# A change to a kernel

A Trainium2 kernel in raw Bass. Each change is traced through the code before it is run; then its result is given, and at the end why.

## The inputs

From the reference program:

~~~python
D_MODEL = 1024
BATCH = 1
SEQ = 512
DEPTH = 2
GRID_W = 64
CTX_LEN = 256
EPS = 1e-6
CONV_DIM = 512
CONV_WIDTH = 31
MLSTM_HEADS = 4
MLSTM_QK = 64
MLSTM_V = 128
MLSTM_CHUNK = 64
AB_SIZES = (CONV_DIM, CONV_DIM, MLSTM_HEADS * MLSTM_QK, MLSTM_HEADS * MLSTM_QK,
            MLSTM_HEADS * MLSTM_V, MLSTM_HEADS * MLSTM_V, 4 * MLSTM_HEADS)
AB_IN = sum(AB_SIZES)
AB_OUT = CONV_DIM + MLSTM_HEADS * MLSTM_V
MLA_HEADS = 16
MLA_Q_LORA = 512
MLA_KV_LORA = 256
MLA_NOPE = 64
MLA_ROPE = 32
MLA_V = 64
MLA_QK = MLA_NOPE + MLA_ROPE
MLA_IN = MLA_Q_LORA + MLA_KV_LORA + MLA_ROPE
ROPE_BASE = 10000.0
ATTN_BLOCK = 128
FFN_DIM = 2816
FFN_CONV_WIDTH = 3
DA_HEADS = 4
DA_HEAD_DIM = 64
DA_V_DIM = 2 * DA_HEAD_DIM
DA_QK = 2 * DA_HEADS * DA_HEAD_DIM
DA_WIDTH = DA_HEADS * DA_V_DIM
DIL_GROUPS = ((128, 1), (512, 4), (2048, 16))
DB_HEADS = 8
DB_HEAD_DIM = 64
DB_WIDTH = DB_HEADS * DB_HEAD_DIM
N_BRANCH = 2
FFN_HIDDEN = -(-8 * D_MODEL // (3 * 256)) * 256
Q_BLOCK = 128
def setup_inputs(seed=0):
    out = dict(first_inputs(seed))
    for name, value in second_inputs(seed + 1).items():
        if name != "x":
            out[name + "_2"] = value
    return out
def setup_inputs(seed=0):
    import zlib
    import numpy as np
    out = dict(_drawn_inputs(seed))
    spreads = {}
    factors = {'ab_ln_b': 4.162,
     'mla_q_norm': 8.0,
     'mla_q_gain': 8.0,
     'mla_k_gain': 8.0,
     'ffn_conv_b': 4.343}
    for name, (base, spread) in spreads.items():
        noise = np.random.default_rng([zlib.crc32(name.encode()), seed]).standard_normal(out[name].shape)
        drawn = base * np.exp(spread * noise) if base else spread * noise
        out[name] = jnp.asarray(drawn.astype(out[name].dtype))
    for name, factor in factors.items():
        out[name] = (out[name] * factor).astype(out[name].dtype)
    return out
~~~

## The kernel

This version passes the check below. Parts that the changes do not touch are left out, as marked.

~~~python
from contextlib import ExitStack
import concourse.bass as bass
import numpy as np
from concourse import mybir
F32 = mybir.dt.float32
F32R = mybir.dt.float32r
ACT = mybir.ActivationFunctionType
ALU = mybir.AluOpType
AX_X = mybir.AxisListType.X
P = 128
D = 1024
KD = D // P
T, C = 512, 256
TC = T + C
SLOTS = 3
LN_EXP = "natural_log_exp_and_others"
EPS = 1e-6
# ... lines 18 to 22 left out
HEADS_A, NOPE, ROPE = 16, 64, 32
QK_A = NOPE + ROPE
# ... lines 25 to 60 left out
G_MLA = [_take(7), _take(3)]
G_HEADS = _take(HEADS_A * 6 // KD)
# ... lines 63 to 94 left out
def program(nc, stream, ada, xT, cT, cond, lam, pcol, cmat, trope, brope, bmask, out):
    with ExitStack() as ctx:
# ... lines 97 to 102 left out
        with nc.sbuf_tensor("under", [P, 4, KD * T], F32) as under:
# ... lines 104 to 124 left out
        pB2 = ctx.enter_context(nc.psum_tensor("pB2", [P, 512], F32))
        bank = [pB[:, 0:512], pB[:, 512:1024], pB2[:, :]]
# ... lines 127 to 145 left out
        def col(name, i=0, parts=slice(0, P)):
            return pc[parts, _cols[name] + i:_cols[name] + i + 1]
# ... lines 148 to 159 left out
        rope_in = sem("rope_in")
# ... lines 161 to 163 left out
        chunk_done = sem("chunk_done")
# ... lines 165 to 172 left out
        nt_ready, nhi_ready, nlo_ready = sem("nt_ready"), sem("nhi_ready"), sem("nlo_ready")
# ... lines 174 to 211 left out
        def wt(s, kt, c0=0, c1=P):
# ... lines 213 to 215 left out
        def rows(hi, lo, width, kt, c0, c1, base=0):
# ... lines 217 to 227 left out
        def pe_first_chunks(pe, g, count, ready, src, width, n, kts=KD):
            for e in range(count):
                pe_wait_chunk(pe, g + e)
            for kt in range(kts):
                pe.wait_ge(*ready(kt))
# ... lines 233 to 237 left out
        def act_hi_part(act, g):
            if not (isinstance(g, Lin) and g.a) and v(g) >= G_ALL:
                return
            s = g % SLOTS
            act.wait_ge(raw_full[s], v((g // SLOTS + 1) * 16))
            act.wait_ge(chunk_done, v(g + 1))
            act.activation(w_hi[:, s, :], w_raw[:, s, :], ACT.Copy).then_inc(hi_ready, 1)
        def done(g):
            return v(g + (1 + SLOTS))
        def ev(g):
            return evac[g % SLOTS], v(g // SLOTS + 2)
        H, B = (h_hi, h_lo), (b_hi, b_lo)
        XH, XB = (xh_hi, xh_lo), (xb_hi, xb_lo)
        ctx_bank = [pT[:, 0:C], pT[:, 512:512 + C], pO[:, 0:C]]
        def act_square(act, name, kt, src, n, ready=None):
            c = NORMS.index(name)
            base = N_BASE[c]
            if ready is not None:
                act.wait_ge(*ready)
            if base + kt >= 2:
                act.wait_ge(sq_used, base + kt - 1)
            act.activation(sq[:, kt % 2, 0:n], src(kt), ACT.Square).then_inc(sq_ready, 1)
        def act_strip_square(act, name, kt, src, n, ready):
            base = N_BASE[NORMS.index(name)]
            act.wait_ge(*ready)
            act.wait_ge(sq_used, base + (4 if kt >= 4 else 0))
            act.activation(sq_strip[kt % 4][:, 0:n], src(kt), ACT.Square).then_inc(sq_ready, 1)
# ... lines 265 to 269 left out
        def act_root(act, name, n, eps=EPS):
            c = NORMS.index(name)
            kts, base = N_KT[c], N_BASE[c]
            act.wait_ge(sq_used, base + kts)
            if c:
                act.wait_ge(nt_ready, base)
            act.activation(rt[:, 0:n], pS[:, 0:n], ACT.Ln, bias=eps, scale=1.0 / (kts * P)).then_inc(rt_ready, 1)
            act.wait_ge(rt_ready, c + 1)
            act.activation(rstd[:, 0:n], rt[:, 0:n], ACT.Exp, scale=-0.5).then_inc(rstd_ready, 1)
        def act_high(act, name, kt, n, width, shift, dst):
            act.wait_ge(nt_ready, N_BASE[NORMS.index(name)] + kt + 1)
            o = dst[2] + kt * width
            if shift is None:
                act.activation(dst[0][:, o:o + n], nt[:, kt % 3, 0:n], ACT.Copy).then_inc(nhi_ready, 1)
            else:
                act.activation(dst[0][:, o:o + n], nt[:, kt % 3, 0:n], ACT.Identity, bias=shift(kt)).then_inc(nhi_ready, 1)
# ... lines 286 to 299 left out
        def dve_norm_tile(dve, name, kt, src, n, width, gain, shift, dst):
            c = NORMS.index(name)
            kts = N_KT[c]
            if kt == 0:
                dve.wait_ge(rstd_ready, c + 1)
                if N_OUT[c]:
                    dve.wait_ge(nlo_ready, N_OUT[c])
            if kt < kts:
                if kt >= 3:
                    dve.wait_ge(nlo_ready, N_OUT[c] + kt - 2)
                dve.scalar_tensor_tensor(nt[:, kt % 3, 0:n], src(kt), gain(kt), rstd[:, 0:n], ALU.mult, ALU.mult
                                         ).then_inc(nt_ready, 1)
            if kt >= 1:
# ... lines 313 to 316 left out
                if shift is None:
                    dve.tensor_tensor(lo, nt[:, k % 3, 0:n], hi.bitcast(F32), ALU.subtract).then_inc(nlo_ready, 1)
                else:
                    dve.scalar_tensor_tensor(lo, nt[:, k % 3, 0:n], shift(k), hi.bitcast(F32), ALU.add, ALU.subtract
                                             ).then_inc(nlo_ready, 1)
        def dve_norm(dve, name, src, n, width, gain, shift=None, dst=None):
            for kt in range(N_KT[NORMS.index(name)] + 1):
                dve_norm_tile(dve, name, kt, src, n, width, gain, shift, dst)
# ... lines 325 to 330 left out
        def pe_norm(pe, name, n):
            for kt in range(N_KT[NORMS.index(name)]):
                pe_square_sum(pe, name, kt, n)
# ... lines 334 to 349 left out
        def norm_done(name):
            c = NORMS.index(name)
            return N_OUT[c] + N_KT[c]
# ... lines 353 to 418 left out
        kr = [view(6144 + i * 3 * T, 3, T) for i in range(2)]
# ... lines 420 to 427 left out
        cq, ckv = view(0, 4, T), view(2048, 2, TC)
# ... lines 429 to 435 left out
        def pe_out(pe, g0, src, width, n, kts=KD, ready=None):
# ... lines 437 to 459 left out
        def act_out(act, g0, made=2):
# ... lines 461 to 513 left out
        def act_joint_ffn(act):
            for p, (j0, nj) in enumerate(PIECES):
# ... lines 516 to 518 left out
                def body(j, made=False):
# ... lines 520 to 531 left out
                    act.wait_ge(*ev(g + 1))
# ... lines 533 to 540 left out
        def dve_joint_ffn(dve):
            for p, (j0, nj) in enumerate(PIECES):
# ... lines 543 to 545 left out
                def body(j):
# ... lines 547 to 550 left out
                    dve.wait_ge(*ev(g))
# ... lines 552 to 608 left out
        def act_ffn(act, call, n, conv, post=None):
            for p, (j0, nj) in enumerate(PIECES):
# ... lines 611 to 613 left out
                def body(j, made=False):
# ... lines 615 to 625 left out
                    else:
                        act.wait_ge(*ev(g))
                        act.activation(cbuf[:, s, 0:n], cbuf[:, s, 0:n], ACT.Silu).then_inc(gelu_ready, 1)
                        act_hi_part(act, g + 3)
                    act.wait_ge(*ev(g + 1))
# ... lines 631 to 641 left out
        def dve_ffn(dve, call, n, conv, layer, out_body, last_body=None):
            for p, (j0, nj) in enumerate(PIECES):
# ... lines 644 to 646 left out
                def body(j):
# ... lines 648 to 650 left out
                    if conv:
                        w = [dcol("ffn_w", j + (layer * 3 + i) * F_TILES) for i in range(3)]
                        dve.wait_ge(*ev(g))
# ... lines 654 to 716 left out
        def pe_gates(pe, i):
            if i == 1:
                pe.wait_ge(*ev(G_QKVO[0]))
                pe.wait_ge(*ev(G_QKVO[1]))
# ... lines 721 to 875 left out
        def act_conv_out(act, x):
            s, j = CONVS[x]
            act.wait_ge(conv_sum, x + 1)
            act.activation(u_at(s)(j), pB[:, x % 2 * 512:x % 2 * 512 + NTOK[s]], ACT.Identity, bias=col("conv_b", j)).then_inc(conv_out, 1)
# ... lines 880 to 905 left out
        def act_ln_root(act, s):
# ... lines 907 to 910 left out
            for kt in range(CT):
                act.wait_ge(centred, s * CT + kt + 1)
                act.wait_ge(sq_used, base + kt - 1)
                act.activation(sq_ln[kt % 2][:, 0:n], u_at(s)(kt), ACT.Square).then_inc(sq_ready, 1)
# ... lines 915 to 919 left out
        def act_ln_silu(act, s):
            base = N_BASE[NORMS.index(LN[s])]
            for kt in range(CT):
                act.wait_ge(nt_ready, base + kt + 1)
                act.activation(u_at(s)(kt), u_at(s)(kt), ACT.Silu, scale=col("ln_g", kt), bias=col("ln_b", kt)).then_inc(ln_silu, 1)
# ... lines 925 to 937 left out
        def dve_ln_low(dve, s, kt, dst, width):
# ... lines 939 to 941 left out
            dve.tensor_tensor(dst[1][:, o], u_at(s)(kt), dst[0][:, o].bitcast(F32), ALU.subtract).then_inc(nlo_ready, 1)
# ... lines 943 to 1026 left out
        def pe_mlstm(pe):
            pe.wait_ge(padded, 1)
            pe.wait_ge(ncm_ready, 1)
            for i in range(10, 13):
                pe.wait_ge(*ev(G_QKVO[1] + i))
# ... lines 1032 to 1057 left out
        def pe_about(pe):
# ... lines 1059 to 1062 left out
            for kt in range(KD):
                if kt == CT:
                    pe_item(pe, ("F", HEADS_M - 1))
                if kt < CT:
                    pe.wait_ge(nlo_ready, N_OUT[NORMS.index("ln_lat")] + kt + 1)
# ... lines 1068 to 1079 left out
        def act_bias_rows(act, q):
# ... lines 1081 to 1083 left out
            act.activation(nbig[q % 2], half_of("N", q)[:, 0:TC], ACT.Copy).then_inc(ml_nb, 1)
# ... lines 1085 to 1108 left out
        def act_head_high(act, h):
            act.wait_ge(hs_val, h + 1)
            o = CT + h
            act.activation(h_hi[:, o * T:o * T + T], hflat[h % 2][:, C:TC], ACT.Copy).then_inc(hs_hi, 1)
            act.activation(b_hi[:, o * C:o * C + C], hflat[h % 2][:, 0:C], ACT.Copy).then_inc(hs_hi, 1)
        def act_mlstm(act):
# ... lines 1115 to 1139 left out
            for kt in range(CT):
                act_ln_high(act, 0, kt, H, T)
# ... lines 1142 to 1163 left out
                last = dve.scalar_tensor_tensor(pk, half_of("S", m)[:, a * P:b * P], QK_M ** -0.5, pk, ALU.mult, ALU.mult)
# ... lines 1165 to 1190 left out
        def dve_head_value(dve, h):
            dve.wait_ge(hs_turned, h + 1)
            dve.scalar_tensor_tensor(hflat[h % 2], half_of("F", h)[:, 0:TC], col("head_gain", h), sig_o[:, h, :], ALU.mult, ALU.mult
                                     ).then_inc(hs_val, 1)
        def dve_head_low(dve, h):
            o = CT + h
            dve.wait_ge(hs_hi, 2 * h + 1)
            dve.tensor_tensor(h_lo[:, o * T:o * T + T], hflat[h % 2][:, C:TC], h_hi[:, o * T:o * T + T].bitcast(F32), ALU.subtract).then_inc(hs_lo, 1)
            dve.wait_ge(hs_hi, 2 * h + 2)
            dve.tensor_tensor(b_lo[:, o * C:o * C + C], hflat[h % 2][:, 0:C], b_hi[:, o * C:o * C + C].bitcast(F32), ALU.subtract).then_inc(hs_lo, 1)
        def dve_mlstm(dve, link):
# ... lines 1202 to 1229 left out
            for kt in range(2):
                dve_ln_low(dve, 0, kt, H, T)
            dve_head_scale(dve, HEADS_M - 1)
            for kt in range(2, CT):
                dve_ln_low(dve, 0, kt, H, T)
# ... lines 1235 to 1238 left out
        SRC = ((H, T), (B, C))
        def pe_glu(pe, s, first=0):
            items(pe, 2 * CT - first, SLOTS, lambda m: pe_chunk(pe, m + G_GLU[s], *SRC[s], NTOK[s]), first)
        def pe_qkvo(pe, s):
            src, width = SRC[s]
            for i in range(13):
                pe_chunk(pe, G_QKVO[s] + i, src, width, NTOK[s])
                if 5 < i <= 9:
                    k = s * HEADS_M + i - 6
                    pe.wait_ge(*ev(G_QKVO[s] + i - 1))
# ... lines 1249 to 1256 left out
        def act_glu(act, s):
            n = NTOK[s]
            act.wait_ge(nlo_ready, norm_done("mix_ctx"))
            for j in range(CT):
                g = G_GLU[s] + 2 * j
                act_hi_part(act, g + 2)
                act.wait_ge(chunk_done, done(g))
                if s * CT + j >= 3:
                    gp = g - 6 if j >= 3 else G_GLU[0] + 2 * (CT + j - 3)
                    act.wait_ge(*ev(gp + 1))
                act.activation(sig_g[(s * CT + j) % 3][:, 0:n], bank[g % SLOTS][:, 0:n], ACT.Sigmoid).then_inc(evac[g % SLOTS], 1)
                act_hi_part(act, g + 3)
        def dve_glu(dve, s):
            n = NTOK[s]
            for j in range(CT):
# ... lines 1272 to 1274 left out
                dve.wait_ge(*ev(g))
# ... lines 1276 to 1278 left out
        def act_qkvo(act, s):
            n, c0 = NTOK[s], SEQ0[s]
            for i in range(13):
                g = G_QKVO[s] + i
                act_hi_part(act, g + 2)
                act.wait_ge(chunk_done, done(g))
                b = bank[g % SLOTS][:, 0:n]
                if i == 0:
                    act.activation(grow[:, c0:c0 + n], b[0:40, :], ACT.Identity, bias=col("gate_row", 0, slice(0, 40))).then_inc(evac[g % SLOTS], 1)
# ... lines 1288 to 1308 left out
        kraw = [view(4608, TC), hsum[:, :, :].rearrange("p a b -> p (a b)")]
        qf, kf = view(5376, 4, T), view(7424, 4, TC)
        va = view(10496, 6, 4 * 64)
        hsq_q = [under[:, b, 6 * T:7 * T] for b in range(2)]
        hsq_l = [under[:, b, 3 * T:4 * T] for b in range(2)]
        hsq_c = [view(3072 + b * C, C) for b in range(2)]
# ... lines 1315 to 1317 left out
        def o_place(p):
            return B if p < PAIRS_A // 2 else H
        score = (pS, pB)
        turn_bank = (bank[2], pO[:, :])
        SCALE_A = QK_A ** -0.5
# ... lines 1323 to 1329 left out
        kr_sq, kr_step, max_ready, scores_seen = sem("kr_sq"), sem("kr_step"), sem("max_ready"), sem("scores_seen")
        def turns_beside(p):
            a, b, g = 2 * p + 2, 2 * p + 3, p // 2
            if p + 1 == PAIRS_A:
                return [[] for _ in range(8)]
            if p % 2:
                return [[("K", a)], [("C", p + 1)], [("SQ", a), ("SK", a)], [("SC", p + 1), ("Q", b)], [("K", b)], [("SQ", b)],
                        [("SK", b)], []]
            return [[("K", a)], [("C", p + 1), ("K", b)], [("V", 3 * g), ("V", 3 * g + 1)], [("SQ", a), ("SK", a)],
# ... lines 1339 to 1345 stand in the diff
            if _p:
                TURNS_A += [("AV", _p - 1), ("R", _p - 1)]
            for _row in turns_beside(_p):
                TURNS_A += _row
        TURNS_A += [("AV", PAIRS_A - 1), ("R", PAIRS_A - 1)]
        def g_query(n):
            return G_HEADS + 3 * (n // 4) + 2 * (n % 4 // 2)
        def g_keys(n):
            return G_HEADS + 3 * (n // 4) + 1
        def bank_of(turn):
            return turn_bank[TURNS_A.index(turn) % 2]
        def pe_bank_free(pe, turn):
# ... lines 1358 to 1361 left out
            if what == "Q":
                pe.wait_ge(q_sq, n + 1)
            elif what == "K":
# ... lines 1365 to 1367 left out
            elif what == "SQ":
                pe.wait_ge(q_ln, n + 1)
            elif what == "SK":
                pe.wait_ge(k_ln, n + 1)
            elif what == "SC":
# ... lines 1373 to 1383 left out
        def pe_turn(pe, turn):
# ... lines 1385 to 1387 left out
            o96 = ones[0:QK_A, 0:QK_A]
            if what == "Q":
# ... lines 1390 to 1396 left out
            elif what == "K":
                g = g_keys(n)
                pe_wait_chunk(pe, g)
                pe_three(pe, dst, [(wt(g % SLOTS, n % 4 * 2 + kt), rows(h_hi, h_lo, TC, kt, C, TC)) for kt in range(2)]).then_inc(k_proj, 1)
            elif what == "C":
                g = g_keys(2 * n)
                for e in range(2):
                    last = pe_three(pe, dst[:, e * C:(e + 1) * C],
                                    [(wt(g % SLOTS, (2 * n + e) % 4 * 2 + kt), rows(h_hi, h_lo, TC, kt, 0, C)) for kt in range(2)])
                last.then_inc(c_proj, 1)
            elif what == "V":
                g = g_keys(4 * (n // 3))
                wv = [w_[:, g % SLOTS, :].rearrange("p (e k c) -> p k e c", e=4, k=2) for w_ in (w_hi, w_lo)]
                for t in (n % 3 * 2, n % 3 * 2 + 1):
                    last = pe_three(pe, dst[:, t % 2 * 256:t % 2 * 256 + 256].rearrange("p (e c) -> p e c", e=4),
                                    [(rows(h_hi, h_lo, TC, kt, t * P, (t + 1) * P), tuple(w_[:, kt, :, 64:128] for w_ in wv)) for kt in range(2)])
# ... lines 1413 to 1416 left out
            elif what == "SQ":
                pe.wait_ge(q_sq, n + 1)
                pe.matmul(dst[0:QK_A, :], o96, hsq_q[n % 2][0:QK_A, :], start=True, stop=True).then_inc(q_sum, 1)
            elif what == "SK":
                pe.wait_ge(k_sq, n + 1)
                pe.matmul(dst[0:QK_A, :], o96, hsq_l[n % 2][0:QK_A, :], start=True, stop=True).then_inc(k_sum, 1)
            elif what == "SC":
                pe.wait_ge(c_sq, n + 1)
                for e in range(2):
                    last = pe.matmul(dst[0:QK_A, e * C:(e + 1) * C], o96, hsq_c[e][0:QK_A, :], start=True, stop=True)
# ... lines 1427 to 1445 left out
        def pe_unit_scores(pe, u):
# ... lines 1447 to 1450 left out
            lhs = qf[0:QK_A, n % 4, t * P:(t + 1) * P]
            pe.matmul(score[u % 2][:, 0:512], lhs, kf[0:QK_A, n % 4, 0:512], start=True, stop=True)
            pe.matmul(score[u % 2][:, 512:TC], lhs, kf[0:QK_A, n % 4, 512:TC], start=True, stop=True).then_inc(a_s, 1)
        def pe_unit_turn(pe, u):
            pe.wait_ge(a_e, u + 1)
            pe.wait_ge(a_ca, u)
            pe.wait_ge(a_cd, u)
            for k in range(6):
                o = k * P if k < 3 else 512 + (k - 3) * P
# ... lines 1460 to 1467 stand in the diff
                    pe_unit_scores(pe, 0)
                    pe_unit_scores(pe, 1)
                pe_turn(pe, turn)
            for p in range(PAIRS_A):
                for turn in turn_ahead(p):
                    pe_turn(pe, turn)
# ... lines 1474 to 1490 left out
        def act_unit_exp(act, u):
# ... lines 1492 to 1496 left out
            act.activation(attP[:, u % 2, :], score[u % 2][:, 0:TC], ACT.Exp, bias=anm[:, u % 4:u % 4 + 1], scale=SCALE_A,
# ... lines 1498 to 1503 left out
        def act_turn(act, turn):
            what, n = turn
            src = bank_of(turn)
            w = dict(bias=EPS, scale=1.0 / QK_A)
            if what == "Q":
# ... lines 1509 to 1511 left out
                act.activation(hsq_q[n % 2][0:QK_A, :], src[0:QK_A, :], ACT.Square).then_inc(q_sq, 1)
            elif what == "K":
# ... lines 1514 to 1516 left out
                act.activation(hsq_l[n % 2][0:NOPE, :], src[0:NOPE, :], ACT.Square).then_inc(k_sq, 1)
            elif what == "C":
                act.wait_ge(c_raw, n + 1)
                act.wait_ge(c_sum, n)
                for e in range(2):
                    last = act.activation(hsq_c[e][0:NOPE, :], src[0:NOPE, e * C:(e + 1) * C], ACT.Square)
                last.then_inc(c_sq, 1)
            elif what == "SQ":
                act.wait_ge(q_sum, n + 1)
                act.wait_ge(head_ready, n)
                act.activation(hrt_ql[0:QK_A, 0:T], src[0:QK_A, :], ACT.Ln, **w).then_inc(q_ln, 1)
            elif what == "SK":
                act.wait_ge(k_sum, n + 1)
                act.wait_ge(head_ready, n)
                act.activation(hrt_ql[0:QK_A, T:2 * T], src[0:QK_A, :], ACT.Ln, **w).then_inc(k_ln, 1)
                act.wait_ge(q_ln, n + 1)
                act.wait_ge(k_ln, n + 1)
                act.activation(hrt_ql[0:QK_A, :], hrt_ql[0:QK_A, :], ACT.Exp, scale=-0.5).then_inc(qk_rs, 1)
            elif what == "SC":
                act.wait_ge(c_sum, n + 1)
                act.wait_ge(head_ready, 2 * n)
                act.activation(hrt_c[0:QK_A, :], src[0:QK_A, :], ACT.Ln, **w).then_inc(c_ln, 1)
                act.wait_ge(c_ln, n + 1)
                act.activation(hrt_c[0:QK_A, :], hrt_c[0:QK_A, :], ACT.Exp, scale=-0.5).then_inc(c_rs, 1)
# ... lines 1541 to 1543 left out
                t = n % 3 * 2
                act.activation(va[:, t:t + 2, :], src.rearrange("p (a b) -> p a b", a=2), ACT.Copy).then_inc(va_copied, 1)
            else:
                act.wait_ge(rows_done, n + 1)
                act.wait_ge(o_lo, n)
                act.activation(o_row, src, ACT.Copy).then_inc(rows_copied, 1)
# ... lines 1550 to 1566 stand in the diff
                    act_turn(act, turn)
                if p:
                    act_turn(act, ("R", p - 1))
                for s, beside in enumerate(turns_beside(p)):
                    u = 8 * p + s
                    act_unit_copy(act, u)
# ... lines 1573 to 1580 left out
                    g = G_HEADS + 3 * (p // 2)
                    if p + 1 < PAIRS_A and p % 2 and s == 5:
                        act_hi_part(act, g + 6)
                    if p % 2 == 0 and s in (4, 6):
                        act_hi_part(act, g + (4 if s == 4 else 5))
            act_turn(act, ("R", PAIRS_A - 1))
            act_pair_high(act, PAIRS_A - 1)
        def dve_unit_max(dve, u):
            p = u % 4
            dve.wait_ge(a_s, u + 1)
            dve.tensor_reduce(amx[:, p:p + 1], score[u % 2][:, 0:TC], AX_X, ALU.max).then_inc(max_ready, 1)
# ... lines 1592 to 1598 left out
        def dve_turn(dve, turn):
            what, n = turn
            b = n % 2
            r, r2 = slice(NOPE, QK_A), slice(QK_A, P)
            kg = col("k_gain", 0, slice(0, NOPE))
            src = None if what == "rotary" else bank_of(turn)
            if what == "Q":
                dve.wait_ge(q_proj, n + 1)
                if n >= 2:
                    dve.wait_ge(head_ready, n - 1)
                dve.tensor_scalar(qraw[b], src, col("q_gain"), None, ALU.mult).then_inc(q_raw, 1)
            elif what == "rotary":
                dve.wait_ge(q_raw, n + 1)
                dve.wait_ge(q_step, 2 * n)
                dve.tensor_tensor(mt1[r, :], qraw[b][r2, :], sinm[r2, :], ALU.mult)
                dve.tensor_tensor(qraw[b][r, :], qraw[b][r, :], cosm[r, :], ALU.mult).then_inc(q_step, 1)
                dve.wait_ge(q_step, 2 * n + 1)
                dve.tensor_tensor(qraw[b][r, :], qraw[b][r, :], mt1[r, :], ALU.add).then_inc(q_step, 1)
            elif what == "K":
                dve.wait_ge(k_proj, n + 1)
                if n >= 2:
                    dve.wait_ge(head_ready, n - 1)
                dve.tensor_scalar(kraw[b][0:NOPE, C:TC], src[0:NOPE, :], kg, None, ALU.mult).then_inc(k_raw, 1)
            elif what == "C":
                dve.wait_ge(c_proj, n + 1)
                dve.wait_ge(head_ready, 2 * n)
                for e in range(2):
                    last = dve.tensor_scalar(kraw[e][0:NOPE, 0:C], src[0:NOPE, e * C:(e + 1) * C], kg, None, ALU.mult)
                last.then_inc(c_raw, 1)
        def dve_head(dve, n):
# ... lines 1629 to 1636 left out
            dve.tensor_tensor(qf[0:QK_A, n % 4, :], qraw[b][0:QK_A, :], hrt_ql[0:QK_A, 0:T], ALU.mult)
            dve.tensor_tensor(kf[0:QK_A, n % 4, C:TC], kraw[b][0:QK_A, C:TC], hrt_ql[0:QK_A, T:2 * T], ALU.mult)
            dve.tensor_tensor(kf[0:QK_A, n % 4, 0:C], kraw[b][0:QK_A, 0:C], hrt_c[0:QK_A, b * C:(b + 1) * C], ALU.mult).then_inc(head_ready, 1)
# ... lines 1640 to 1643 left out
            dve.reciprocal(ars[:, o:o + 8], asum[:, o:o + 8]).then_inc(rows_ready, 1)
        def dve_pair_scale(dve, p):
            dve.wait_ge(av_done, p + 1)
            dve.wait_ge(rows_copied, p + 1)
            dve.tensor_tensor(o_row, bank_of(("AV", p)), o_row, ALU.mult).then_inc(av_scaled, 1)
        def dve_pair_low(dve, p):
# ... lines 1650 to 1677 stand in the diff
                    dve_turn(dve, turn)
                if p:
                    dve_pair_scale(dve, p - 1)
                for s, beside in enumerate(turns_beside(p)):
                    u = 8 * p + s
                    dve_unit_copy(dve, u)
                    for turn in beside[:-1]:
                        dve_turn(dve, turn)
                    if u + 2 < UNITS:
                        dve_unit_max(dve, u + 2)
                    for turn in beside[-1:]:
                        dve_turn(dve, turn)
                    if s == 0 and p + 1 < PAIRS_A:
                        dve_turn(dve, ("rotary", 2 * p + 2))
                    if s == 1 and p:
                        dve_pair_low(dve, p - 1)
                    if p + 1 < PAIRS_A:
                        if s == (4 if p % 2 else 5):
                            dve_head(dve, 2 * p + 2)
                        if s == 6:
                            dve_turn(dve, ("rotary", 2 * p + 3))
# ... lines 1699 to 1706 left out
        def pe_mla_in(pe):
            lat, ctx_ = G_MLA
            chunk = lambda j: pe_chunk(pe, lat + j, H, T, T)
            ctx_chunk = lambda j: pe_chunk(pe, ctx_ + j, B, C, C)
            pe_first_chunks(pe, lat, 2, normed("mla_lat"), H, T, T)
# ... lines 1712 to 1715 left out
            pe_strip_end(pe, "mla_ctx", C)
            chunk(4)
            chunk(5)
            for kt in range(2):
                pe_square_sum(pe, "cq", kt, T)
            chunk(6)
# ... lines 1722 to 1732 stand in the diff
            places += [ckv[:, j, 0:C] for j in range(2)] + [kraw[0][r, 0:C]]
            g0 = G_MLA[0]
            def evacuate(j):
                g = g0 + j
                n = T if j < 7 else C
                rows_ = r if j in (6, 9) else slice(0, P)
                if j:
                    act_hi_part(act, g + 2)
                act.wait_ge(chunk_done, done(g))
                act.activation(places[j], bank[g % SLOTS][rows_, 0:n], ACT.Copy).then_inc(evac[g % SLOTS], 1)
            def highs(name, width, shift, dst):
                for kt in range(N_KT[NORMS.index(name)]):
                    act_high(act, name, kt, C if "ctx" in name else T, width, shift, dst)
            ctx_in = ev(g_ffn_end(0))
            act.preload_act_table_set(LN_EXP)
            for kt in range(4):
                act_strip_square(act, "mla_ctx", kt, tile_of(xc, C), C, ctx_in)
            evacuate(0)
            evacuate(1)
            for kt in range(4, KD - 1):
                act_strip_square(act, "mla_ctx", kt, tile_of(xc, C), C, ctx_in)
            evacuate(2)
            act_strip_part(act, "mla_ctx", C)
            act_strip_square(act, "mla_ctx", KD - 1, tile_of(xc, C), C, ctx_in)
            evacuate(3)
            act_hi_part(act, g0 + 6)
            act_root(act, "mla_ctx", C)
            highs("mla_ctx", C, lambda kt: modc(1, 0, kt, 1), (*B, 0))
            act.wait_ge(chunk_done, done(g0 + 4))
            act.activation(places[4], bank[(g0 + 4) % SLOTS][:, 0:T], ACT.Copy).then_inc(evac[(g0 + 4) % SLOTS], 1)
            for kt in range(2):
                act_square(act, "cq", kt, tile_of(cq), T)
            evacuate(5)
# ... lines 1766 to 1784 stand in the diff
                if m >= 3:
                    dve.wait_ge(perm_b, m - 2)
                dve.scalar_tensor_tensor(nt[:, m % 3, :], bank[(g0 + m) % SLOTS][:, 0:T], modc(1, 5, m, 0), x[:, m, :], ALU.mult, ALU.add
                                         ).then_inc(evac[(g0 + m) % SLOTS], 1)
            return body
        def act_permute(act, g0):
            act.preload_act_table_set(LN_EXP)
            for m in range(KD):
                act_hi_part(act, g0 + 2 + m)
                if m == KD - 1:
                    act_strip_part(act, "mixpre0", T)
                act.wait_ge(*ev(g0 + m))
                act.activation(x[:, m, :].rearrange("p (q j t) -> p q j t", q=TB, j=4),
                               nt[:, m % 3, :].rearrange("p (q t j) -> p q j t", q=TB, j=4), ACT.Copy).then_inc(perm_b, 1)
                act_strip_square(act, "mixpre0", m, tile_of(x), T, (perm_b, m + 1))
# ... lines 1800 to 1845 left out
        def halves(c):
            return slice(c * 64, c * 64 + 64)
        def each(c):
            return slice(c * T, c * T + T)
# ... lines 1850 to 1854 left out
        def pe_products(pe, l, a, b):
            for pos in range(a, b):
# ... lines 1857 to 1861 left out
                (wh, wl), (hh, hl) = wt(s, kt), rows(*H, T, kt, 0, T)
# ... lines 1863 to 1877 left out
        def pe_scores(pe, l, u, t):
# ... lines 1879 to 1886 left out
            q, k = qr[par], kr[par]
# ... lines 1888 to 1918 left out
        def pe_weighted(pe, l, u, t):
            n, par = (l * TURNS + u) * TB + t, u % 2
            first, cnt = turn_chunks(u)
            if t == 0:
                for k in range(first + 2 * cnt // 3, first + cnt):
                    pe.wait_ge(*ev(G_DIFF[l] + k))
# ... lines 1925 to 1957 left out
        def pe_pairs(pe, l):
            g = G_DIFF[l]
            pe_first_chunks(pe, g, 2, normed(f"mixpre{l}"), H, T, T)
# ... lines 1961 to 1982 left out
        def act_chunk(act, l, k):
# ... lines 1984 to 2009 left out
            act_hi_part(act, g + SLOTS)
# ... lines 2011 to 2087 left out
        def dve_rope(dve, link, l, k):
# ... lines 2089 to 2098 left out
            dve.wait_ge(*ev(G_DIFF[l] + k))
# ... lines 2100 to 2154 left out
        def dve_value(dve, l, u):
            dve.wait_ge(o_turned, KD + l * TURNS + u + 1)
            if diff(u):
                dve.tensor_scalar(of, pO[:, :], col("subln", l), 1.0 - lambda_init(l), ALU.mult, ALU.mult).then_inc(o_val, 1)
# ... lines 2159 to 2218 left out
        def act_merge(act, l):
            for k in range(EARLY):
                act.wait_ge(*ev(G_MERGE[l] + k))
                act.activation(sg[k], sg[k], ACT.Sigmoid).then_inc(gates_ready, 1)
            for m in range(KD - 2):
                act.wait_ge(chunk_done, done(g_both(l, m)))
                act_hi_part(act, g_both(l, m) + SLOTS)
                for c in range(2):
                    g = g_gate(l, m + 2) + c
                    act.wait_ge(chunk_done, done(g))
                    act.wait_ge(*ev(g_both(l, m)))
# ... lines 2230 to 2240 left out
        def dve_merge(dve, l):
            for m in range(KD):
# ... lines 2243 to 2249 left out
                else:
                    dve.wait_ge(*ev(g_gate(l, m) + 1))
                dve.tensor_tensor(tm[:, 0, :], bank[s][:, :], sg[m % 2 * 2], ALU.mult)
                dve.tensor_tensor(tm[:, 1, :], second(m), sg[m % 2 * 2 + 1], ALU.mult).then_inc(evac[s], 1)
                dve.wait_ge(*ev(g))
# ... lines 2255 to 2268 left out
        def dve_post(dve, name, l, gain, before):
            c = NORMS.index(name)
            dve.wait_ge(rstd_ready, c + 1)
            for kt in range(KD + 1):
                if kt < KD:
                    if kt >= 3:
                        dve.wait_ge(x_ready, before * KD + kt - 2)
                    dve.scalar_tensor_tensor(nt[:, kt % 3, :], f[:, kt, :], col(gain, l * KD + kt), rstd, ALU.mult, ALU.mult
# ... lines 2277 to 2281 left out
        def dve_post_split(dve, l):
# ... lines 2283 to 2285 left out
            for kt in range(KD + 2):
                if kt < KD:
                    if kt >= 3:
                        dve.wait_ge(x_ready, 2 * l * KD + kt - 2)
                    dve.scalar_tensor_tensor(nt[:, kt % 3, :], f[:, kt, :], col("mix_post", l * KD + kt), rstd, ALU.mult, ALU.mult
# ... lines 2291 to 2295 left out
                if kt >= 2:
                    k = kt - 2
                    dve.wait_ge(nhi_ready, pre + k + 1)
                    o = slice(k * T, k * T + T)
                    dve.scalar_tensor_tensor(h_lo[:, o], x[:, k, :], col("ffn_pre", l * KD + k), h_hi[:, o].bitcast(F32),
                                             ALU.mult, ALU.subtract).then_inc(nlo_ready, 1)
        def act_scaled(act, l):
# ... lines 2303 to 2305 left out
            for kt in range(KD):
                act.wait_ge(x_ready, 2 * l * KD + kt + 1)
                act.activation(h_hi[:, kt * T:kt * T + T], x[:, kt, :], ACT.Identity, scale=col("ffn_pre", l * KD + kt)).then_inc(nhi_ready, 1)
                if kt == KD - 1:
                    act_strip_part(act, name, T)
                act_strip_square(act, name, kt, tile_of(x), T, (x_ready, 2 * l * KD + kt + 1))
            act_root(act, name, T)
        def tile_of(t_, n=T):
            return lambda kt: t_[:, kt, 0:n]
        def gains(name, l):
            return lambda kt: col(name, l * KD + kt)
# ... lines 2317 to 2367 left out
        def _(pe):
# ... lines 2369 to 2371 left out
            pe_norm(pe, "mix_lat", T)
            for k in range(ADA_FIRST):
                pe_ada(pe, k)
            pe_first_chunks(pe, G_GLU[0], 2, normed("mix_lat"), H, T, T)
            pe_norm(pe, "mix_ctx", C)
            pe_glu(pe, 0, 2)
            pe.wait_ge(nlo_ready, norm_done("mix_ctx"))
# ... lines 2379 to 2384 left out
            pe.wait_ge(nlo_ready, norm_done("ln_ctx"))
# ... lines 2386 to 2391 left out
            for l in range(LAYERS):
                if l:
                    pe_norm(pe, f"mixpre{l}", T)
                pe_pairs(pe, l)
                pe_merge(pe, l)
                pe_out_sums(pe, G_OUT[l], H, T, T, KD, lambda kt: (m_lo, l * KD + kt + 1), f"mixpost{l}")
                pe_ffn(pe, 2 + l, f"ffnpre{l}", T, T, f"ffnpost{l}")
        @block.scalar
        def _(act):
# ... lines 2401 to 2403 left out
            act_hi_part(act, 0)
            act_hi_part(act, 1)
            xt, xct = tile_of(x), tile_of(xc, C)
            act_norm(act, "mix_lat", xt, T, T, None, lambda kt: modc(0, 0, kt, 0), (*H, 0))
# ... lines 2408 to 2414 left out
            act_root(act, "ffn_lat", T)
            for m in range(KD):
                act_hi_part(act, G_ABOUT[1] + 2 + m)
                act_high(act, "ffn_lat", m, T, T, lambda kt: modc(0, 3, kt, 0), (*H, 0))
                if m == KD - 1:
                    act_strip_part(act, "ffn_ctx", C)
                act_strip_square(act, "ffn_ctx", m, xct, C, ev(G_ABOUT[1] + m))
            act_hi_part(act, G_FFN[0] + 2)
# ... lines 2423 to 2425 left out
            act.dma_start(cosm, trope[0]).then_inc(rope_in, 16)
            act.dma_start(sinm, trope[1]).then_inc(rope_in, 16)
            act_hi_part(act, G_MLA[0] + 2)
            act_norm(act, "mla_lat", xt, T, T, None, lambda kt: modc(1, 0, kt, 0), (*H, 0), done(g_ffn_end(0)), squares=False)
# ... lines 2430 to 2432 left out
            for dst, src in ((masks, bmask), (cos2, brope[0]), (sin2, brope[1])):
                act.dma_start(dst, src).then_inc(rope_in, 16)
            act_out_squares(act, G_MLAOUT, SLOTS, "mla_ffn", xt, T)
            act_hi_part(act, G_FFN[1] + 2)
            act_norm(act, "mla_ffn", xt, T, T, None, lambda kt: modc(1, 3, kt, 0), (*H, 0),
# ... lines 2438 to 2442 left out
            ft = tile_of(f)
            for l in range(LAYERS):
                act_hi_part(act, G_DIFF[l] + 2)
                act_norm(act, f"mixpre{l}", xt, T, T, None, None, (*H, 0), done(G_DIFF[l] - 1),
# ... lines 2447 to 2451 left out
                act_hi_part(act, G_FFN[2 + l] + 2)
# ... lines 2453 to 2456 left out
        def _(dve):
# ... lines 2458 to 2476 left out
            xt, xct = tile_of(x), tile_of(xc, C)
# ... lines 2478 to 2483 left out
            dve_norm(dve, "mix_lat", xt, T, T, mods(0, 1, 0), mods(0, 0, 0), (*H, 0))
            dve_norm(dve, "mix_ctx", xct, C, C, mods(0, 1, 1), mods(0, 0, 1), (*B, 0))
# ... lines 2486 to 2495 left out
            for m in range(KD + 1):
                dve_norm_tile(dve, "ffn_lat", m, xt, T, T, mods(0, 4, 0), mods(0, 3, 0), (*H, 0))
                if m < KD:
                    dve_residual(dve, G_ABOUT[1], m, xc, C, 0, 2, 1)
            dve_norm(dve, "ffn_ctx", xct, C, C, mods(0, 4, 1), mods(0, 3, 1), (*XH, 0))
            dve.memset(gpad_c[:, :, 0:1], 0.0)
            dve.memset(gpad_c[:, :, C + 1:C + 2], 0.0)
            pad_gates(T, 2)
            dve_joint_ffn(dve)
# ... lines 2505 to 2513 stand in the diff
            pad_gates(T, 3)
            dve_ffn(dve, 1, T, True, 1, residual_body(dve, x, T, 1, 0), permuted_body(dve))
            dve.wait_ge(lam_exp, 1)
            for l in range(LAYERS):
                nl = neg_lam[:, l:l + 1]
                link(dve, dve.tensor_tensor(nl, lam_s[:, 2 * l + 1:2 * l + 2], lam_s[:, 2 * l:2 * l + 1], ALU.subtract))
                link(dve, dve.tensor_scalar(nl, nl, lambda_init(l), None, ALU.subtract))
            dve.wait_ge(rope_in, 32 + 48)
            for l in range(LAYERS):
                dve_norm(dve, f"mixpre{l}", xt, T, T, gains("mix_pre", l), None, (*H, 0))
# ... lines 2524 to 2548 left out
WITH_PARTNERS = np.concatenate([np.arange(QK_A), NOPE + PARTNER])
def weight_stream(a):
# ... lines 2551 to 2563 left out
    rope[:, NOPE:QK_A] = w[:, 768:800]
    rope[:, QK_A:] = w[:, 768:800][:, PARTNER]
# ... lines 2566 to 2569 left out
    for h0 in range(0, HEADS_A, 4):
        queries = []
        for h in (h0, h0 + 2):
            pair = np.zeros((P, KD, P), uq.dtype)
            for e in range(2):
                pair[:, e * 4:e * 4 + 4] = uq[:, (h + e) * QK_A + WITH_PARTNERS].reshape(4, P, P).transpose(1, 0, 2)
# ... lines 2576 to 2580 left out
    for l in range(LAYERS):
# ... lines 2582 to 2586 left out
        tile = lambda m: slice(m * P, (m + 1) * P)
# ... lines 2588 to 2597 left out
def feature_columns(a):
# ... lines 2599 to 2605 left out
    for n, k in (("conv_b", "ab_conv_b"), ("ln_g", "ab_ln_g"), ("ln_b", "ab_ln_b"), ("head_gain", "ab_head_gain"),
                 ("q_norm", "mla_q_norm"), ("kv_norm", "mla_kv_norm")):
        put(n, cols_of(a[k][0]))
    p[:, _cols["q_gain"]] = a["mla_q_gain"][0][WITH_PARTNERS]
    p[:, _cols["k_gain"]] = a["mla_k_gain"][0][WITH_PARTNERS]
# ... lines 2611 to 2617 left out
def shape_constants():
# ... lines 2619 to 2633 left out
    trope[0, NOPE:QK_A] = np.repeat(np.cos(ang).T, 2, 0)
    trope[1, QK_A:] = np.repeat(np.sin(ang).T, 2, 0) * np.where(np.arange(ROPE) % 2 == 0, -1.0, 1.0)[:, None]
# ... lines 2636 to 2679 left out
~~~

## The check

Each version is built for the chip and then run in the instruction-level simulator with its race detector on. The run must end, and the outputs must be finite and agree with the reference within bounds. A version can fail by a data race, a semaphore race, a deadlock, NaN or inf, wrong values, a read of memory that it has not written, or a refusal by the build. The simulator fills memory that was never written with NaN and refuses most reads of bytes that still belong to an earlier tile.

## Change 1, to the kernel above

~~~diff
--- before.py
+++ after.py
@@ -1339,7 +1339,7 @@
                     [("V", 3 * g + 2), ("SC", p + 1)], [("Q", b)], [("SQ", b), ("SK", b)], []]
         def turn_ahead(p):
             return [("Q", 2 * p + 2)] if p + 1 < PAIRS_A else []
-        FIRST_TURNS = [("Q", 0), ("K", 0), ("Q", 1), ("K", 1), ("SQ", 0), ("SK", 0), ("C", 0), ("SC", 0), ("SQ", 1), ("SK", 1)]
+        FIRST_TURNS = [("Q", 0), ("Q", 1), ("K", 0), ("K", 1), ("SQ", 0), ("SK", 0), ("C", 0), ("SC", 0), ("SQ", 1), ("SK", 1)]
         TURNS_A = list(FIRST_TURNS)
         for _p in range(PAIRS_A):
             TURNS_A += turn_ahead(_p)
@@ -1460,8 +1460,13 @@
                 last = pe.transpose(pT[:, o:o + P], attP[:, u % 2, k * P:(k + 1) * P], ident)
             last.then_inc(a_t, 1)
         def pe_mla_heads(pe):
-            pe.wait_ge(nlo_ready, norm_done("ckv_lat"))
             for turn in FIRST_TURNS:
+                if turn == ("Q", 0):
+                    pe.wait_ge(nlo_ready, norm_done("cq"))
+                if turn == ("Q", 1):
+                    pe_norm(pe, "ckv_ctx", C)
+                if turn == ("K", 0):
+                    pe.wait_ge(nlo_ready, norm_done("ckv_lat"))
                 if turn == ("C", 0):
                     pe.wait_ge(nlo_ready, norm_done("ckv_ctx"))
                 if turn == ("SQ", 1):
@@ -1550,17 +1555,25 @@
         def act_pair_high(act, p):
             act.wait_ge(av_scaled, p + 1)
             act.activation(o_place(p)[0][:, p * T:(p + 1) * T], o_row, ACT.Copy).then_inc(o_hi, 1)
+        def act_rope_squares(act, places, span, ready):
+            act.wait_ge(*ready)
+            for b in range(2):
+                last = act.activation(places[b][NOPE:QK_A, :], kraw[0][NOPE:QK_A, span], ACT.Square)
+            last.then_inc(kr_sq, 1)
         def act_mla_heads(act):
-            for b in range(2):
-                act.activation(hsq_l[b][NOPE:QK_A, :], kraw[0][NOPE:QK_A, C:TC], ACT.Square)
-                last = act.activation(hsq_c[b][NOPE:QK_A, :], kraw[0][NOPE:QK_A, 0:C], ACT.Square)
-            last.then_inc(kr_sq, 1)
-            act_hi_part(act, G_HEADS + 2)
             for turn in FIRST_TURNS:
                 if turn == ("SQ", 1):
                     act_unit_exp(act, 0)
                     act_unit_exp(act, 1)
                 act_turn(act, turn)
+                if turn == ("Q", 0):
+                    act_root(act, "ckv_ctx", C)
+                if turn == ("Q", 1):
+                    for kt in range(2):
+                        act_high(act, "ckv_ctx", kt, C, TC, None, (*H, 0))
+                    act_rope_squares(act, hsq_c, slice(0, C), ev(G_MLA[1] + 2))
+                if turn == ("K", 1):
+                    act_hi_part(act, G_HEADS + 2)
             act_hi_part(act, G_HEADS + 3)
             for p in range(PAIRS_A):
                 for turn in turn_ahead(p):
@@ -1650,28 +1663,38 @@
             dve.wait_ge(o_hi, p + 1)
             o = slice(p * T, (p + 1) * T)
             dve.tensor_tensor(o_place(p)[1][:, o], o_row, o_place(p)[0][:, o].bitcast(F32), ALU.subtract).then_inc(o_lo, 1)
-        def dve_mla_heads(dve):
-            r, r2 = slice(NOPE, QK_A), slice(QK_A, P)
+        def dve_rope_keys(dve):
+            r, r2, kr = slice(NOPE, QK_A), slice(QK_A, P), kraw[0]
+            gain = col("k_gain", 0, slice(NOPE, P))
             dve.wait_ge(kr_sq, 1)
-            kr = kraw[0]
-            dve.tensor_scalar(kr[NOPE:P, :], kr[NOPE:P, :], col("k_gain", 0, slice(NOPE, P)), None, ALU.mult).then_inc(kr_step, 1)
+            dve.tensor_scalar(kr[NOPE:P, C:TC], kr[NOPE:P, C:TC], gain, None, ALU.mult).then_inc(kr_step, 1)
             dve.wait_ge(kr_step, 1)
             dve.tensor_tensor(mt1[r, :], kr[r2, C:TC], sinm[r2, :], ALU.mult)
             dve.tensor_tensor(kr[r, C:TC], kr[r, C:TC], cosm[r, :], ALU.mult).then_inc(kr_step, 1)
             dve.wait_ge(kr_step, 2)
             dve.tensor_tensor(kr[r, C:TC], kr[r, C:TC], mt1[r, :], ALU.add).then_inc(kr_step, 1)
-            dve.wait_ge(kr_step, 3)
+        def dve_rope_context(dve):
+            r, kr = slice(NOPE, QK_A), kraw[0]
+            dve.wait_ge(kr_sq, 2)
+            dve.tensor_scalar(kr[r, 0:C], kr[r, 0:C], col("k_gain", 0, r), None, ALU.mult).then_inc(kr_step, 1)
+            dve.wait_ge(kr_step, 4)
             dve.tensor_copy(kraw[1][r, :], kr[r, :]).then_inc(kr_step, 1)
-            dve.wait_ge(kr_step, 4)
+            dve.wait_ge(kr_step, 5)
+        def dve_mla_heads(dve):
             for turn in FIRST_TURNS:
                 if turn == ("SQ", 1):
                     dve_unit_max(dve, 0)
                     dve_unit_max(dve, 1)
                 dve_turn(dve, turn)
-                if turn[0] == "Q":
-                    dve_turn(dve, ("rotary", turn[1]))
+                if turn == ("Q", 1):
+                    dve_turn(dve, ("rotary", 0))
+                if turn == ("K", 0):
+                    dve_norm(dve, "ckv_ctx", tile_of(ckv, C), C, TC, lambda kt: col("kv_norm", kt), None, (*H, 0))
+                if turn == ("K", 1):
+                    dve_rope_context(dve)
                 if turn == ("SC", 0):
                     dve_head(dve, 0)
+            dve_turn(dve, ("rotary", 1))
             dve_head(dve, 1)
             for p in range(PAIRS_A):
                 for turn in turn_ahead(p):
@@ -1722,11 +1745,9 @@
             for kt in range(2, 4):
                 pe_square_sum(pe, "cq", kt, T)
             pe.wait_ge(nlo_ready, norm_done("mla_ctx"))
-            ctx_chunk(0)
-            ctx_chunk(1)
+            for j in range(3):
+                ctx_chunk(j)
             pe_norm(pe, "ckv_lat", T)
-            ctx_chunk(2)
-            pe_norm(pe, "ckv_ctx", C)
         def act_mla_in(act):
             r = slice(NOPE, P)
             places = [cq[:, j, :] for j in range(4)] + [ckv[:, j, C:TC] for j in range(2)] + [kraw[0][r, C:TC]]
@@ -1766,19 +1787,18 @@
             for kt in range(2, 4):
                 act_square(act, "cq", kt, tile_of(cq), T)
             evacuate(6)
+            act_rope_squares(act, hsq_l, slice(C, TC), ev(g0 + 6))
             act_root(act, "cq", T)
             highs("cq", T, None, (*B, KD * C))
             evacuate(7)
             for kt in range(2):
                 act_square(act, "ckv_lat", kt, lambda k: ckv[:, k, C:TC], T)
             evacuate(8)
+            evacuate(9)
             act_root(act, "ckv_lat", T)
-            highs("ckv_lat", TC, None, (*H, C))
-            evacuate(9)
             for kt in range(2):
                 act_square(act, "ckv_ctx", kt, tile_of(ckv, C), C)
-            act_root(act, "ckv_ctx", C)
-            highs("ckv_ctx", TC, None, (*H, 0))
+            highs("ckv_lat", TC, None, (*H, C))
         def permuted_body(dve):
             def body(g0, m):
                 dve.wait_ge(chunk_done, done(g0 + m))
@@ -2505,9 +2525,9 @@
             dve_norm(dve, "mla_lat", xt, T, T, mods(1, 1, 0), mods(1, 0, 0), (*H, 0))
             dve_norm(dve, "mla_ctx", xct, C, C, mods(1, 1, 1), mods(1, 0, 1), (*B, 0))
             dve_norm(dve, "cq", tile_of(cq), T, T, lambda kt: col("q_norm", kt), None, (*B, KD * C))
+            dve.wait_ge(rope_in, 32)
+            dve_rope_keys(dve)
             dve_norm(dve, "ckv_lat", lambda kt: ckv[:, kt, C:TC], T, TC, lambda kt: col("kv_norm", kt), None, (*H, C))
-            dve_norm(dve, "ckv_ctx", tile_of(ckv, C), C, TC, lambda kt: col("kv_norm", kt), None, (*H, 0))
-            dve.wait_ge(rope_in, 32)
             dve_mla_heads(dve)
             dve_out_residual(dve, G_MLAOUT, x, T, 1, 2, 0)
             dve_norm(dve, "mla_ffn", xt, T, T, mods(1, 4, 0), mods(1, 3, 0), (*H, 0))
~~~

### Trace

1. Hunks in order.
 - FIRST_TURNS: ("Q", 1) moves ahead of ("K", 0), so the parities of `turn_bank` change: Q0 pB2, Q1 pO, K0 pB2, K1 pO. The later entries keep their banks.
 - `pe_mla_heads`: the opening wait for `ckv_lat` becomes a wait for `cq`. `pe_norm("ckv_ctx")` goes before Q1, and the `ckv_lat` wait before K0.
 - ACT heads: rope squares become a helper. The root and highs of `ckv_ctx` and the squares into `hsq_c` go among the first turns, and the hi part of `G_HEADS + 2` comes after K1.
 - DVE heads: rope work is split into `dve_rope_keys` (kr_step 1 to 3) and `dve_rope_context` (4 to 5). The rotaries move, and the `ckv_ctx` norm follows K0.
 - `pe_mla_in`: three ctx chunks run, then `ckv_lat` sums; the `ckv_ctx` sums leave.
 - `act_mla_in`: rope squares into `hsq_l` after `evacuate(6)`, `evacuate(9)` earlier, `ckv_lat` highs last, `ckv_ctx` root and highs gone.
 - DVE main: `rope_in` wait and rope keys before `ckv_lat`; `ckv_ctx` norm gone.

2. Is `hsq_l` free when written early? It is `under[:, b, 3 * T:4 * T]`, columns 1536 to 2047. If `under` rows 0 and 1 are h_hi and h_lo (the lines are left out), this is tile 3 of the `mla_lat` result, read by all seven latent chunks. `evacuate(6)` waits `chunk_done, done(g0 + 6)`, the last of them. The Trainium skill's page on TensorE states that matmuls start and complete in program order, so all reads of H are over. The `ckv_lat` highs write 256 to 767 and 1024 to 1535, below 1536. Closed.

3. Does `hsq_c` hit live data? `view(3072 + b * C, C)` covers 3072 to 3583, and `ckv = view(2048, 2, TC)` puts `ckv[:, 1, C:TC]` in exactly those columns. Its last foreign reader is the DVE's `ckv_lat` tile. ACT writes `hsq_c` after `act_high(act, "ckv_ctx", ...)`, which waits for nt_ready increments that come after `ckv_lat` on the DVE. The source, kraw[0] columns 0 to 255, has `ev(G_MLA[1] + 2)`. Closed.

4. Rope counters. Keys: kr_sq 1 (ACT after `evacuate(6)`), then kr_step 1, 2, 3. Context: kr_sq 2, kr_step 4, copy 5, wait 5. Waiting for 4 includes the add that made 3, since the same engine issues them in order and the count is cumulative. Only rows 64 to 95 of the context are scaled now; rows 96 to 127 fed just the latent rotary product. `dve_head(0)` follows the copy, so values hold. Rotary 0 waits q_step 0 and rotary 1 waits q_step 2; rotary 1 precedes `dve_head(1)`. Good.

5. Can the new interleave deadlock? PE: Q0, `ckv_ctx` sums, Q1, K0. ACT: Q0, root (needs those sums), Q1, highs (need DVE nt). DVE: Q0, Q1, rotary 0, K0 (needs PE K0), norm. PE K0 needs nlo of `ckv_lat`, whose ACT highs lie in `act_mla_in`, and bank release from Q0, which ACT gives before its root. PE C0 waits for `ckv_ctx` nlo, made by the DVE after K0. No cycle appears.

6. rstd and pS reuse. `act_root("ckv_ctx")` waits `nt_ready, base`, so the DVE has finished reading the `ckv_lat` rstd. The squares of `ckv_ctx` read what evacuates 7 and 8 wrote on ACT; `act_root("ckv_lat")` between them waits its own `rt_ready, c + 1`, raised after those copies. Closed.

7. What did the removed PE order protect? Formerly PE ran `pe_norm(pe, "ckv_ctx", C)` and waited for `ckv_lat` nlo before Q0. The `ckv_ctx` squares came after `evacuate(9)`, so every context bank was evacuated before Q0 wrote `turn_bank[0] = bank[2]`, which is pB2. Now, before Q0, PE has only: the three ctx chunks, `pe_norm("ckv_lat")` and nlo of `cq`. ACT raises the `ckv_lat` squares after `evacuate(7)` and before `evacuate(8)`. The `cq` lows depend on ACT work before `evacuate(7)`. So neither implies evacuate 8 or 9.

8. Which chunk lies in pB2? `bank[g % SLOTS]` needs g0 modulo 3. Rebuilt from printed counts: two GLU sets of 2 * CT = 8, two QKVO sets of 13, two ABOUT sets of 8, making 58; then FFN 0 with 22 tiles, 44 up chunks plus 8 down chunks per piece. Three pieces of at most 8 tiles give 68, so g0 = 126, though the allocation lines are left out. Then pB2 holds j = 2, 5 and 8. The last is ctx chunk 1, g = 134, copied by `evacuate(8)`. Four pieces would give g0 = 134 and put chunk j = 9 there, later still. A remainder of 1 would leave j = 7, which the squares cover.

9. Does the weight wait of Q0 close it? `g_query(0)` is G_HEADS = g0 + 10 if allocated directly after G_MLA. Its hi part is `act_hi_part(act, g + 2)` at the head of `evacuate(8)`, ahead of that step's `act.activation(places[j], bank[...]...)`. So hi_ready for Q0's weights can be raised before the copy out of pB2 is even issued. The low part follows raw and hi, and has no printed link to the copy. PE can pass the weight wait and write pB2 while ACT still reads chunk 134.

10. Could `pe_bank_free` stop it? Its printed branches wait for releases by an earlier turn ("Q" gives `q_sq`, and so on), and Q0 has no earlier turn in TURNS_A. Four lines of its head and the body of "Q" in `pe_turn` are left out; the passing order needed no evac wait there, because of step 7. The diff adds none. Q1 on pO has no G_MLA chunk under it.

11. The consequence is a TensorE write against a ScalarE read of one bank and the same quadrants with nothing ordering them. The Trainium skill's PSUM page says such a pair raises a collision and that colliding reads return wrong data. A race detector sees it by ordering alone. Values could also suffer, since places[8] is a context tile of ckv, but the unordered pair is met first.

12. Other neighbours: K0 overwriting pB2 is released by `q_sq`. Moving `act_hi_part(act, G_HEADS + 2)` after K1 keeps the hi_ready order, since G_HEADS and G_HEADS + 1 were made in evacuates 8 and 9, and no first turn reads chunk +2. Each operand remains a legal partition slice starting at 64 or 96.

13. Weighing. The deep dependency chains hold. The one exposed place is Q0 writing pB2 with the evacuation of a context chunk no longer implied. This rests on the chunk count of step 8 and on no unseen wait in the omitted lines. The forecast is a data race on pB2 between PE's Q0 and ACT's `evacuate(8)`.

Verdict before the run: it fails with a data race (chance of passing: 38 in 100).

### Result

The version failed with a data race.

~~~text
PsumBankConflict: PSUM bank conflict (core 0): PE WRITE(pB2) and the earlier Activation READ(pB2) both use PSUM bank 2, partitions 0-31, and nothing orders them: the earlier instruction is Activation instruction #639 and engine PE is only synchronized with Activation instructions through #638.
Prior Instruction I-18547 : ACT Activation wait:S[chunk_done]>=138 out=[dt.float32@arena_set+2816:[[13300, 128], [1, 256]]] in=[dt.float32@pB2_set:[[512, 128], [1, 256]], 0, 1, 0] func=ActivationFunctionType.Copy  update:S[evac2]++1
Current Instruction I-5253 :  PE Matmult wait:S[evac1]>=46 out=[dt.float32@pB2_set:[[512, 128], [1, 512]]] in=[dt.float32r@b_hi_set+2048:[[4096, 128], [1, 512]], dt.float32r@w_hi_set+1024:[[3072, 128], [1, 128]]] start_tensor_calc=True stop_tensor_calc=False tile_size=(128, 128) tile_position=(0, 0) 
~~~

## Trying a fix

Steps 7 to 9 found this fault: ACT's wait `chunk_done` >= 138 gives g = 134, copied by `evacuate(8)`, instruction #639; PE is ordered only through #638. Its `evac1` >= 46 answers to chunk 133. Q0 needs the release of chunk 134, `ev(G_MLA[1] + 1)`.

~~~diff
--- before.py
+++ after.py
@@ -1464,4 +1464,5 @@
                 if turn == ("Q", 0):
                     pe.wait_ge(nlo_ready, norm_done("cq"))
+                    pe.wait_ge(*ev(G_MLA[1] + 1))
                 if turn == ("Q", 1):
                     pe_norm(pe, "ckv_ctx", C)
~~~

The wait is for `evac2` at 134 // 3 + 2 = 46, which the copy of chunk 134 raises, so Q0 writes pB2 after that read. `evacuate(8)` needs only context chunks PE has already issued, so no cycle arises. Chunk 135 lies in bank 0 and is covered by the `ckv_lat` wait before the scores. The remaining risk is an early write into an aliased view, such as `mt1` or `qraw`, whose lines are left out. Chance of passing: 82 in 100.

The patched version passed the check.

The run confirms that the one added wait orders Q0's write after the copy. It was not run on a chip. The patch cures the fault and gives up only the overlap of Q0 with that copy. The forecast's "needs only context chunks PE has already issued" is too narrow: `act_hi_part(act, g + 2)` also waits on `raw_full[s]`, for weights that Q0 needs anyway. The aliasing risk was a guess at left-out lines. No other printed place needs mending.

## Why change 1 failed

The deciding rule, from the message and the Trainium skill's PSUM page, is that two engines on one bank and quadrant need an order. Before the change `pe_norm(pe, "ckv_ctx", C)`, whose squares ACT made after `evacuate(9)`, stood ahead of Q0 and gave it. So did the opening wait for the `ckv_lat` lows, whose highs ACT made after `evacuate(8)`. The change moved both behind Q0. That page measures a hardware error and wrong data for colliding reads, so a run on a chip would be harmed whenever the two overlap (not run).

The trace in hindsight. The forecast of a data race was right. Steps 7 to 9 decided it, and they hold: the moved `ckv_ctx` sums, pB2 holding the context chunk, and the weight's hi part issued before the copy.

Step 8 rested on left-out allocation lines and a guess of three pieces; the message bears out g0 = 126. Step 10 left lines of `pe_bank_free` and the "Q" turn open. The message shows that PE does wait on an evacuation there, but on that of the chunk before. The patched version carries only the one added wait, so the closings of steps 2 to 6 and 12 stand in the simulator.

To carry over. When a change moves a matmul sum or a wait that implied that a PSUM bank had been emptied, name the bank's last evacuation. Check that the next writer waits for that copy's own increment or for one that is ordered after the copy. The increment of a hi part issued before the copy does not serve.
